# A change to a kernel

A Trainium2 kernel in raw Bass. Each change is traced through the code before it is run; then its result is given, and at the end why.

## The inputs

From the reference program:

~~~python
D_MODEL = 2048
BATCH = 1
SEQ = 512
DEPTH = 1
GRID_W = 64
ROPE_THETA = 10000.0
Q_BLOCK = 128
RMS_EPS = 1e-6
MLA_HEADS = 8
MLA_Q_RANK = 512
MLA_KV_RANK = 256
MLA_NOPE_DIM = 128
MLA_ROPE_DIM = 64
MLA_V_DIM = 128
GQA_HEADS = 8
GQA_KV_HEADS = 2
GQA_HEAD_DIM = 128
GQA_GROUP = GQA_HEADS // GQA_KV_HEADS
N_EXPERTS = 16
EC_CAPACITY = 2
EXPERT_FF = 1024
IN_WIDTHS = (
    MLA_Q_RANK,
    MLA_KV_RANK,
    MLA_ROPE_DIM,
    GQA_HEADS * GQA_HEAD_DIM,
    GQA_KV_HEADS * GQA_HEAD_DIM,
    GQA_KV_HEADS * GQA_HEAD_DIM,
    D_MODEL,
    D_MODEL,
)
IN_COLS = sum(IN_WIDTHS)
IN_SPLITS = tuple(int(s) for s in np.cumsum(IN_WIDTHS)[:-1])
kernel_name = "hybrid_mla_gqa_axial_ec_moe_encoder"
_drawn_inputs = setup_inputs
def setup_inputs(seed: int = 0) -> dict:
    key = jax.random.key(seed)
    ks = jax.random.split(key, 24)
    f32 = jnp.float32
    L = DEPTH
    def w(k, shape, fan_in):
        return jax.random.normal(k, shape, f32) * (fan_in ** -0.5)
    def gain(k, shape):
        return 1.0 + 0.02 * jax.random.normal(k, shape, f32)
    return {
        "x": jax.random.normal(ks[0], (BATCH, SEQ, D_MODEL), f32),
        "c": jax.random.normal(ks[1], (BATCH, D_MODEL), f32),
        "w_ada": w(ks[2], (L, D_MODEL, 6 * D_MODEL), D_MODEL),
        "b_ada": 0.02 * jax.random.normal(ks[3], (L, 6 * D_MODEL), f32),
        "g_mix": gain(ks[4], (L, D_MODEL)),
        "w_in": w(ks[5], (L, D_MODEL, IN_COLS), D_MODEL),
        "g_cq": gain(ks[6], (L, MLA_Q_RANK)),
        "g_ckv": gain(ks[7], (L, MLA_KV_RANK)),
        "w_uq": w(ks[8], (L, MLA_Q_RANK, MLA_HEADS * (MLA_NOPE_DIM + MLA_ROPE_DIM)), MLA_Q_RANK),
        "w_ukv": w(ks[9], (L, MLA_KV_RANK, MLA_HEADS * (MLA_NOPE_DIM + MLA_V_DIM)), MLA_KV_RANK),
        "g_qn": gain(ks[10], (L, GQA_HEAD_DIM)),
        "g_kn": gain(ks[11], (L, GQA_HEAD_DIM)),
        "w_br_a": w(ks[12], (L, MLA_HEADS * MLA_V_DIM, D_MODEL), MLA_HEADS * MLA_V_DIM),
        "w_br_b": w(ks[13], (L, GQA_HEADS * GQA_HEAD_DIM, D_MODEL), GQA_HEADS * GQA_HEAD_DIM),
        "w_out": w(ks[14], (L, D_MODEL, D_MODEL), D_MODEL),
        "g_ffn": gain(ks[15], (L, D_MODEL)),
        "w_router": w(ks[16], (L, D_MODEL, N_EXPERTS), D_MODEL),
        "w_e_gate": w(ks[17], (L, N_EXPERTS, D_MODEL, EXPERT_FF), D_MODEL),
        "w_e_up": w(ks[18], (L, N_EXPERTS, D_MODEL, EXPERT_FF), D_MODEL),
        "w_e_down": w(ks[19], (L, N_EXPERTS, EXPERT_FF, D_MODEL), EXPERT_FF),
        "g_final": gain(ks[20], (D_MODEL,)),
    }
def setup_inputs(seed=0):
    import zlib
    import numpy as np
    out = dict(_drawn_inputs(seed))
    spreads = {}
    factors = {'g_mix': 6.085,
     'g_cq': 8.0,
     'g_ckv': 8.0,
     'g_qn': 8.0,
     'g_kn': 7.905,
     'g_ffn': 2.917,
     'g_final': 2.875}
    for name, (base, spread) in spreads.items():
        noise = np.random.default_rng([zlib.crc32(name.encode()), seed]).standard_normal(out[name].shape)
        drawn = base * np.exp(spread * noise) if base else spread * noise
        out[name] = __import__('jax').numpy.asarray(drawn.astype(out[name].dtype))
    for name, factor in factors.items():
        out[name] = (out[name] * factor).astype(out[name].dtype)
    return out
~~~

## The kernel

This version passes the check below. Parts that the changes do not touch are left out, as marked.

~~~python
import math
from contextlib import ExitStack
import numpy as np
import concourse.bass as bass
from concourse import mybir
P = 128
D = 2048
S = 512
T = S // P
KD = D // P
QR, KVR, ROPE, DH = 512, 256, 64, 128
HM, HG, KVG = 8, 8, 2
LAT = QR + KVR + ROPE
GQ = (HG + 2 * KVG) * DH
NE, FF = 16, 1024
CAP = 2 * S // NE
W = 512
EPS = 1e-6
MLA_SCALE = float(DH + ROPE) ** -0.5
GQA_SCALE = float(DH) ** -0.5
NSTAGE, NSPLIT = 8, 2
ADA_W, NADA = 1024, 4
ADA_BLOCKS = 6 * D // ADA_W
ADA_FIRST = 4
AHEAD = 5
ADA_AT = [(0, 1), (2, 3, 4), (5, 6, 7), (8, 9), (10, 11), (12, 13), (14, 15), ()]
# ... lines 27 to 33 stand in the diff
N_EXP = N_OUT + 32
G_Z, G_GATE = 0, 20
G_BR = G_GATE + 32
G_OUT = G_BR + 32
G_EXP = G_OUT + 16
PAIRS = NE // 2
ROWS = 2
KG = KD // ROWS
DJ = ROWS // 2
EC, NSLOT = 6 * KG, 24 // ROWS
USES = EC // NSLOT
C_ID, C_FOLD, C_IOTA, C_QTAB = 0, 128, 192, 256
C_KC, C_KS, C_GC, C_GS, C_TRI, C_END = 768, 896, 1024, 1280, 1536, 1664
def shape_constants():
    half = ROPE // 2
    freqs = (np.float32(10000.0) ** (-np.arange(half, dtype=np.float32) / np.float32(half))).astype(np.float32)
    def tables(pos):
        a = pos.astype(np.float32)[:, None] * freqs[None, :]
        return np.cos(a).astype(np.float32), np.sin(a).astype(np.float32)
    t = np.arange(S)
    c1, s1 = tables(t)
    cr, sr = tables(t // 64)
    cc, sc = tables(t % 64)
    k = np.zeros((P, C_END), np.float32)
    k[:, C_ID:C_ID + P] = np.eye(P)
    k[:, C_FOLD:C_FOLD + 64] = np.concatenate([np.eye(64), np.eye(64)])
    k[:, C_IOTA:C_IOTA + 64] = np.arange(1, 65)[None, :]
    k[:, C_TRI:C_END] = np.triu(np.ones((P, P)))
    k[:, C_QTAB:C_QTAB + S] = np.concatenate([c1.T, c1.T, -s1.T, s1.T])
    def by_tile(a):
        return a.reshape(T, P, -1).transpose(1, 0, 2).reshape(P, -1)
    k[:, C_KC:C_KS] = by_tile(c1)
# ... lines 66 to 69 left out
def encoder_block(nc, x, c, w_ada, b_ada, g_mix, w_in, g_cq, g_ckv, w_uq, w_ukv, g_qn, g_kn,
                  w_br_a, w_br_b, w_out, g_ffn, w_router, w_e_gate, w_e_up, w_e_down, g_final,
                  consts, sig_gates, out):
# ... lines 73 to 77 left out
    w_ada_v = w_ada[0].rearrange("(k p) n -> p k n", p=P)
# ... lines 79 to 91 left out
    with ctx:
# ... lines 93 to 102 left out
        def at(region, offset, name, shape, dt=F32):
            size = 4 * math.prod(shape[1:])
            assert offset + size <= sizes[region], (name, offset, size)
            return nc.alloc_sbuf_tensor_at(name, shape, dt, offset=base[region] + offset)
        stage = at("ring", 0, "stage", [P, NSTAGE, 2, W])
        w_hi = at("ring", 32 * KB, "w_hi", [P, NSPLIT, 2, W], F32R)
        w_lo = at("ring", 40 * KB, "w_lo", [P, NSPLIT, 2, W], F32R)
        ada_tile = at("ada", 0, "ada_tile", [P, NADA, ADA_W])
        ada_acc = at("ada", 16 * KB, "ada_acc", [P, ADA_W])
        sil32 = at("ada", 16 * KB, "sil32", [P, KD, 32])
        zeros = at("ada", 18 * KB, "zeros", [P, W])
        sh_tile = at("B", 13 * KB, "sh_tile", [P, 4, ADA_W])
        sh_tiles = [sh_tile[:, i, :] for i in range(4)] + [ada_tile[:, i, :] for i in range(NADA)]
        sh_acc = [at("B", (29 + 4 * i) * KB, f"sh_acc{i}", [P, ADA_W]) for i in range(2)]
        sc_rows = at("B", 0, "sc_rows", [P, W])
        wq = at("ada", 0, "wq", [P, 2, 4, 256])
        wkv = at("ada", 8 * KB, "wkv", [P, 2, 2, 256])
        q_stage = at("ada", 0, "q_stage", [P, T, DH])
        k_stage = at("ada", 2 * KB, "k_stage", [P, T, DH])
        cqT = at("ada", 12 * KB, "cqT", [P, 4, S])
        gt_row = at("ada", 0, "gt_row", [P, D])
        sel = at("ada", 8 * KB, "sel", [P, T, 2, CAP])
        selT = at("ada", 10 * KB, "selT", [P, S], F32R)
        h2T = at("ada", 12 * KB, "h2T", [P, 2, S])
        w_rt = at("ada", 16 * KB, "w_rt", [P, KD, NE])
        tri = at("ada", 10 * KB, "tri", [P, P])
        over = at("ada", 10 * KB + 512, "over", [P, T, 2, NE])
        limits = at("ada", 11 * KB, "limits", [NE, 2, P])
        w_rta = at("ada", 18 * KB, "w_rta", [P, KD, NE])
        shiftT = at("ada", 17 * KB, "shiftT", [NE, P])
# ... lines 133 to 138 stand in the diff
        mT_lo = at("A", 32 * KB, "mT_lo", [P, KD, S], F32R)
        xgT = at("A", 0, "xgT", [P, KD, 2, CAP])
        heT = at("A", 8 * KB, "heT", [P, 8, P])
        sg = at("A", 12 * KB, "sg", [P, 2, W])
        y32 = [at("A", (16 + 2 * i) * KB, f"y32_{i}", [P, W]) for i in range(4)]
        y_lo = [at("A", (16 + 2 * i) * KB, f"y_lo_{i}", [P, W], F32R) for i in range(4)]
        y_hi = [at("A", (24 + 2 * i) * KB, f"y_hi_{i}", [P, W], F32R) for i in range(2)]
        diag1 = [at("A", (16 + 2 * i) * KB, f"diag1_{i}", [P, 4, P]) for i in range(4)]
        affT = at("A", 0, "affT", [64, S // 2])
        work = at("A", KB, "work", [64, 2, S // 2])
        top = at("A", 3 * KB, "top", [64, CAP])
        top_rev = at("A", 3 * KB + 256, "top_rev", [32, CAP])
        top_all = at("A", 3 * KB + 512, "top_all", [32, CAP])
        top_le = at("A", 3 * KB + 768, "top_le", [32, CAP])
        keep = at("A", 4 * KB, "keep", [P, T, NE])
        place = at("A", 4 * KB + 256, "place", [P, T, NE])
        room = at("A", 4 * KB + 512, "room", [P, NE])
        e_slot = [at("ring", 8 * i * KB, f"e_slot{i}", [P, ROWS, 2 * W]) for i in range(6)]
        e_slot += [at("AB", (29 + 8 * i) * KB, f"e_slot{6 + i}", [P, ROWS, 2 * W]) for i in range(5)]
        e_slot += [at("ada", 12 * KB, "e_slot11", [P, ROWS, 2 * W])]
        res = [at("A", 8 * i * KB, f"res{i}", [P, D]) for i in (0, 1, 6, 7)]
        x_sb = at("B", 0, "x_sb", [P, T, D])
        zc = at("B", 0, "zc", [P, T, LAT])
        zg = at("B", 13 * KB, "zg", [P, T, GQ])
        mT = at("B", 0, "mT", [P, KD, S])
        x1 = at("B", 5 * KB, "x1", [P, T, D])
        probs1 = at("B", 0, "probs1", [P, T, S])
# ... lines 166 to 203 left out
        ident = small("ident", [P, P])
        iota = small("iota", [P, 64])
        qtab = small("qtab", [P, S])
# ... lines 207 to 230 left out
        bank = [ctx.enter_context(nc.psum_tensor(f"bank{i}", [P, W], F32)) for i in range(8)]
# ... lines 232 to 236 left out
        consts_in, ident_in, rows_in = sem("consts_in"), sem("ident_in"), sem("rows_in")
        x_in = [sem(f"x_in{t}") for t in range(T)]
        cols_done, cols_ready, sigc_ready, siluc_ready = sem("cols_done"), sem("cols_ready"), sem("sigc_ready"), sem("siluc_ready")
        ada_full = [sem(f"ada_full{i}") for i in range(NADA)]
# ... lines 241 to 243 left out
        std_ready, rstd_ready, xn_ready = sem("std_ready"), sem("rstd_ready"), sem("xn_ready")
        xT_done, xT_act, xT_dve = sem("xT_done"), sem("xT_act"), sem("xT_dve")
        h32_ready, hT_hi_ready, hT_lo_ready = sem("h32_ready"), sem("hT_hi_ready"), sem("hT_lo_ready")
        sh_full = [sem(f"sh_full{i}") for i in range(4)]
        sc_used, sc_rows_ready, sc_col_done, sh_done = sem("sc_used"), sem("sc_rows_ready"), sem("sc_col_done"), sem("sh_done")
        cor_full = [sem(f"cor_full{i}") for i in range(NCOR)]
        sh32_ready, cor_used, cor_rows_ready, cor_done, cor_added = (
            sem("sh32_ready"), sem("cor_used"), sem("cor_rows_ready"), sem("cor_done"), sem("cor_added"))
        tab_in = sem("tab_in")
        zstd_ready, zr_ready, zpost_ready = sem("zstd_ready"), sem("zr_ready"), sem("zpost_ready")
        sig_out = [sem(f"sig_out{i}") for i in range(4)]
        pro_done, pro_ready = sem("pro_done"), sem("pro_ready")
        hw_full = [sem("hw_full0"), sem("hw_full1")]
        qn_done, qr_done, kn_done, v_done = sem("qn_done"), sem("qr_done"), sem("kn_done"), sem("v_done")
        qn_ready, qr_ready, kn_ready, v_ready = sem("qn_ready"), sem("qr_ready"), sem("kn_ready"), sem("v_ready")
        qs_ready, ks_ready = sem("qs_ready"), sem("ks_ready")
        s_done, nmax_ready, exp_done, p_ready = sem("s_done"), sem("nmax_ready"), sem("exp_done"), sem("p_ready")
        nmx_seq, rinv_seq = sem("nmx_seq"), sem("rinv_seq")
        pT_done, pT_ready, pv_done, o_hi, o_lo = sem("pT_done"), sem("pT_ready"), sem("pv_done"), sem("o_hi"), sem("o_lo")
        sg_full = [sem("sg_full0"), sem("sg_full1")]
        diag_ready, row_done, row_ready = sem("diag_ready"), sem("row_done"), sem("row_ready")
        mT_ready, m_hi, m_lo, x1_in, x1_ready = sem("mT_ready"), sem("m_hi"), sem("m_lo"), sem("x1_in"), sem("x1_ready")
        sq2_seq, shift_done, shift_ready, wrta_ready, h2T_act = (
            sem("sq2_seq"), sem("shift_done"), sem("shift_ready"), sem("wrta_ready"), sem("h2T_act"))
        choice_ready, choice_done = sem("choice_ready"), sem("choice_done")
        wr_in, std2_ready, rstd2_ready, xn2_ready = sem("wr_in"), sem("std2_ready"), sem("rstd2_ready"), sem("xn2_ready")
        h2T_done, h2T_ready, logit_done = sem("h2T_done"), sem("h2T_ready"), sem("logit_done")
        lsub_ready, lexp_ready, aff_ready, affT_done = sem("lsub_ready"), sem("lexp_ready"), sem("aff_ready"), sem("affT_done")
        e_full = [sem(f"e_full{i}") for i in range(NSLOT)]
        e_used = sem("e_used")
        sel_ready, selT_done, selT_ready, val_done, val_ready = sem("sel_ready"), sem("selT_done"), sem("selT_ready"), sem("val_done"), sem("val_ready")
        gather_done, xg_ready, sgm_ready, silu_ready, he_ready = (
            sem("gather_done"), sem("xg_ready"), sem("sgm_ready"), sem("silu_ready"), sem("he_ready"))
        tr_done, heT_ready = sem("tr_done"), sem("heT_ready")
        y32_ready, yhi_ready, ylo_ready = sem("y32_ready"), sem("yhi_ready"), sem("ylo_ready")
# ... lines 279 to 290 stand in the diff
            if b < 3:
                eng.wait_ge(acc_done, 3 * blk + b + 1)
            else:
                eng.wait_ge(chunk_used, n_end + NSPLIT)
        @block.sync
        def _(sp):
            def load_chunk(n, c, src):
                sp.wait_ge(lo_ready, n + 1)
                width = src.shape[2]
                sp.dma_start(stage[:, c % NSTAGE, :, 0:width], src).then_inc(stage_full[c % NSTAGE], 16)
            def load_ada(m, k, r):
                sp.wait_ge(ada_done, m + 1)
                sp.dma_start(ada_tile[:, k % NADA, :], w_ada_v[:, k, ds(r * ADA_W, ADA_W)]).then_inc(ada_full[k % NADA], 16)
            for row, n, src in ((32, 16, c[0]), (0, 16, g_mix[0]), (16, 16, g_ffn[0]), (48, 4, g_cq[0]), (52, 2, g_ckv[0])):
                sp.dma_start(prow[row:row + n, :], src.rearrange("(k p) -> k p", p=P)).then_inc(rows_in, 16)
            sp.dma_start(brow[:, :], b_ada[0].rearrange("(k p) -> k p", p=P)).then_inc(rows_in, 16)
            sp.dma_start(ffn_rows[0:KG, :, :], g_ffn[0].rearrange("(k p j) -> k p j", p=P, j=ROWS)).then_inc(rows_in, 16)
            sp.dma_start(ffn_rows[KG:3 * KG, :, :], b_ada[0, 3 * D:5 * D].rearrange("(k p j) -> k p j", p=P, j=ROWS)).then_inc(rows_in, 16)
# ... lines 309 to 326 stand in the diff
                    sh_count[0] += 1
                    if m == 0:
                        sp.wait_ge(xT_done, 16)
                    if m >= KD + 8:
                        sp.wait_ge(sh_done, m - 7)
                    elif m >= KD + 4:
                        sp.wait_ge(sc_used, 32)
                    elif m >= 4:
                        sp.wait_ge(sh_done, m - 3)
                    i, full, _ = shift_slot(m)
                    sp.dma_start(sh_tiles[i], w_ada_v[:, m % KD, ADA_W * (m // KD):ADA_W * (m // KD + 1)]).then_inc(full, 16)
            def load_latent(n):
                c8, col, width = n // 2, QR * (n % 2), (QR, KVW)[n % 2]
                load_chunk(N_Z + n, n, w_in_v[:, 2 * c8:2 * c8 + 2, col:col + width])
# ... lines 341 to 350 stand in the diff
                load_shift(1)
                load_scale(2)
                load_latent(4 * q - 1)
                load_shift(1)
                load_scale(4)
                load_latent(4 * q)
                load_shift(1)
                load_latent(4 * q + 1)
                load_shift(2)
            load_latent(14)
            load_shift(2)
            load_latent(15)
            load_shift(3)
            for n, shifts in ((16, 3), (17, 3), (18, 3), (19, 3), (20, 0), (21, 0), (22, 0), (23, 0)):
                load_gqa(n)
                load_shift(shifts)
            for c8 in range(8):
                load_gqa(24 + c8)
                half, u = c8 // 4, c8 % 4
                if c8 < NCOR:
                    sp.wait_ge(hT_lo_ready, 2 * KD)
                else:
                    sp.wait_ge(cor_used, c8 - NCOR + 1)
                sp.dma_start(cor_tile[c8 % NCOR][:, :, :], w_in_v[:, 4 * u:4 * u + 4, HALF * half:HALF * (half + 1)])\
                    .then_inc(cor_full[c8 % NCOR], 16)
            def load_ada_at(r, c8):
                for k in ADA_AT[c8]:
# ... lines 378 to 413 left out
            sp.wait_ge(ada_done, NADA + KD * (ADA_BLOCKS - ADA_FIRST))
# ... lines 415 to 439 left out
            sp.dma_start(tri[:, :], consts[:, C_TRI:C_END]).then_inc(wr_in, 16)
# ... lines 441 to 446 left out
            def load_expert_chunk(p, c, last_pair):
                stage_of, g, e = c // (2 * KG), c % (2 * KG) // 2, c % 2
                slot = e_slot[c % NSLOT]
                if stage_of == 2 and last_pair and g < KG // 2:
                    rows = slice(g % 2 * ROWS, (g % 2 + 1) * ROWS)
                    dst, src = slot[:, :, :], w_down_last_v[g // 2, 2 * p + e, :, rows, 0:2 * W]
                elif stage_of == 2 and last_pair:
                    jd, u = 2 + (g - KG // 2) // 2, g % 2
                    dst = slot[:, :, :].rearrange("p j (i n) -> p (j i) n", n=W)
                    src = w_down_last_v[u, 2 * p + e, :, :, jd * W:(jd + 1) * W]
                else:
                    src = (w_gate_v, w_up_v, w_down_v)[stage_of][g][:, ds(2 * p + e, 1), :]
                    dst = slot[:, :, :].rearrange("p j n -> p (j n)").unsqueeze(1)
                sp.dma_start(dst, src).then_inc(e_full[c % NSLOT], 16)
# ... lines 461 to 487 left out
        def _(pe):
            mm = nc.tensor.matmul
# ... lines 490 to 492 left out
            nc.tensor.transpose(bank[5][:, 0:54], prow[:, :], ident[0:54, 0:54])
            nc.tensor.transpose(bank[5][:, 64:160], brow[:, :], ident[0:96, 0:96])
            for j in range(ROWS):
                last = nc.tensor.transpose(bank[5][:, 160 + 3 * KG * j:160 + 3 * KG * (j + 1)], ffn_rows[:, :, j], ident[0:3 * KG, 0:3 * KG])
            last.then_inc(cols_done, 1)
            def ada_columns(i, done, count, ada_acc=ada_acc, by_rows=False):
                ada_rows = ada_acc[:, :].rearrange("q (k p j) -> q k p j", p=P, j=ROWS)
                pe.wait_ge(done, count)
                pe.wait_ge(ada_col_ready, i + 1)
                for i in range(8):
                    piece = ada_rows[:, i // ROWS, :, i % ROWS] if by_rows else ada_acc[:, i * P:(i + 1) * P]
                    last = mm(bank[7][:, i:i + 1], piece, ones[:, 0:1], start=True, stop=True)
                last.then_inc(ada_col_done, 1)
            def shift_columns(half):
                ada_columns(half, sh_done, KD * (half + 1), sh_acc[half])
            def later_columns(r, by_rows=False):
                ada_columns(r - 2, ada_done, KD * (r - ADA_FIRST + 1) + NADA, by_rows=by_rows)
            def dense_block(n0, g0, chunks, k0, act_hi, act_lo, weights_stationary, ready=None, ready_from=0, before=None, free_from=None):
                for cc in range(chunks):
                    if before is not None:
                        before(cc)
                    if ready is not None:
                        pe.wait_ge(ready, ready_from + 2 * cc + 2)
                    pe.wait_ge(hi_ready, n0 + cc + 1)
                    s = (k0 // 2 + cc) % NSPLIT
                    for b in range(4):
                        if cc == 0:
                            pe.wait_ge(acc_free, (g0 if free_from is None else free_from) + b + 1)
                        passes = [(act_hi, w_hi), (act_lo, w_hi), (act_hi, w_lo)]
                        for i, (a, w) in enumerate(passes):
                            if b == 0 and i == 2:
                                pe.wait_ge(lo_ready, n0 + cc + 1 + NSTAGE)
                            for kk in range(2):
                                first = cc == 0 and i == 0 and kk == 0
                                end = cc == chunks - 1 and i == 2 and kk == 1
                                k = 2 * cc + kk + k0
                                if weights_stationary:
                                    last = mm(bank[b][:, :], w[:, s, kk, b * P:(b + 1) * P], a[:, k, :], start=first, stop=end)
                                else:
                                    last = mm(bank[b][:, :], a[:, k, b * P:(b + 1) * P], w[:, s, kk, :], start=first, stop=end)
                        if b == 3:
# ... lines 534 to 558 stand in the diff
                for i in range(4):
                    last = mm(bank[7][:, i:i + 1], sc_rows[:, i * P:(i + 1) * P], ones[:, 0:1], start=True, stop=True)
                last.then_inc(sc_col_done, 1)
            def latent_chunk(n, between):
                cc, second = n // 2, n % 2
                pe.wait_ge(hT_lo_ready, 2 * cc + 2)
                pe.wait_ge(hi_ready, N_Z + n + 1)
                s = n % NSPLIT
                for b in range(4):
                    if b == 2:
                        between()
                    if not second:
                        parts = [(bank[b][:, :], 0, W)]
                    elif b < 3:
                        parts = [(bank[4 + b][:, 0:KVW], 0, KVW)]
                    else:
                        parts = [(bank[4][:, KVW:W], 0, W - KVW), (bank[5][:, KVW:2 * KVW + KVW - W], W - KVW, KVW)]
                    for i, (a, w) in enumerate([(hT_hi, w_hi), (hT_lo, w_hi), (hT_hi, w_lo)]):
                        if b == 0 and i == 2:
                            pe.wait_ge(lo_ready, N_Z + n + 1 + NSTAGE)
                        for kk in range(2):
                            first = cc == 0 and i == 0 and kk == 0 and not (second and b != 2)
                            end = cc == 7 and i == 2 and kk == 1 and not (second and b < 2)
                            for acc, w0, w1 in parts:
                                last = mm(acc, a[:, 2 * cc + kk, b * P:(b + 1) * P], w[:, s, kk, w0:w1], start=first, stop=end)
                    if b == 3:
# ... lines 585 to 597 stand in the diff
                    shift_columns(0)
                def between():
                    if q < 3:
                        for v in ((0,), (1,), (2, 3), ())[u]:
                            scale_unit(q + 1, v)
                latent_chunk(n, between)
            def shift_ahead(cc):
                if cc == 3:
                    shift_columns(1)
            def correction(cc):
                half, u = cc // 4, cc % 4
                if cc == 0:
                    pe.wait_ge(sh32_ready, 2)
                    pe.wait_ge(acc_free, 12)
                pe.wait_ge(cor_full[cc % NCOR], 16 * (cc // NCOR) + 16)
                for j in range(4):
                    last = mm(bank[4 + half][32 * j:32 * j + 32, 0:HALF], sh32[:, 4 * u + j, :], cor_tile[cc % NCOR][:, j, :],
                              start=u == 0, stop=u == 3)
                last.then_inc(cor_used, 1)
            def correction_rows(cc):
                if cc == 0:
                    pe.wait_ge(cor_rows_ready, 2)
                    for half, b in ((0, 6), (1, 4)):
                        mm(bank[b][:, 0:HALF], ones[:, :], cor_rows[:, half, :], start=True, stop=True).then_inc(cor_done, 1)
            dense_block(N_Z + 16, G_Z + 8, 8, 0, hT_hi, hT_lo, False, ready=hT_lo_ready, ready_from=KD, before=shift_ahead, free_from=G_Z + 4)
            dense_block(N_Z + 24, G_Z + 12, 8, 0, hT_hi, hT_lo, False, before=correction)
            dense_block(N_Z + 32, G_Z + 16, 8, 0, hT_hi, hT_lo, False, before=correction_rows)
# ... lines 625 to 634 left out
            for i in range(7):
                if i >= 4:
                    pe.wait_ge(pro_ready, i - 3)
                for t in range(T):
                    src = kr2[:, t, :] if i == 6 else zc[:, t, i * P:(i + 1) * P]
                    last = nc.tensor.transpose(bank[4 + i % 4][:, t * P:(t + 1) * P], src, ident[:, :])
                last.then_inc(pro_done, 1)
            def project_mla(H, b, use):
                pe.wait_ge(hw_full[b], 64 * use)
                pe.wait_ge(v_ready, H + 1)
                for k in range(4):
                    last = mm(bank[5][:, :], wq[:, b, k, P:2 * P], cqT[:, k, :], start=k == 0, stop=k == 3)
                last.then_inc(qr_done, 1)
                pe.wait_ge(o_lo, H + 1)
                for k in range(4):
                    last = mm(bank[4][:, :], wq[:, b, k, 0:P], cqT[:, k, :], start=k == 0, stop=k == 3)
                last.then_inc(qn_done, 1)
                pe.wait_ge(qr_ready, H + 1)
                for t in range(T):
                    for k in range(2):
                        last = mm(bank[5][:, t * P:(t + 1) * P], ckvT[:, k, t * P:(t + 1) * P], wkv[:, b, k, P:2 * P],
# ... lines 656 to 658 left out
                for k in range(2):
                    last = mm(bank[4][:, :], wkv[:, b, k, 0:P], ckvT[:, k, :], start=k == 0, stop=k == 1)
                last.then_inc(kn_done, 1)
            def scores_mla(H):
                for qb in range(4):
                    pe.wait_ge(exp_done, 4 * H + qb + 1)
                    mm(bank[qb][:, :], qr[:, qb * P:(qb + 1) * P], krT[:, :], start=True, stop=False)
                    if qb == 0:
                        pe.wait_ge(kn_ready, H + 1)
                    mm(bank[qb][:, :], qn[:, qb * P:(qb + 1) * P], kn[:, :], start=False, stop=True).then_inc(s_done, 1)
            def attend(Hp, b):
                pe.wait_ge(p_ready, Hp + 1)
                def times_v(kt):
# ... lines 672 to 674 left out
                    mm(bank[4][:, :], v_sb[:, b, kt, :], pT[:, kt % 2, :], start=kt == 0, stop=kt == 3).then_inc(pv_done, 1)
                for kt in range(4):
                    pe.wait_ge(pT_ready, 4 * Hp + kt + 1)
                    for qb in range(4):
                        last = nc.tensor.transpose(bank[6 + kt % 2][:, qb * P:(qb + 1) * P],
                                                   probs[b][:, qb, kt * P:(kt + 1) * P], ident[:, :])
# ... lines 681 to 694 left out
            def transpose_q(H):
                pe.wait_ge(qs_ready, H - HM + 1)
                for t in range(T):
                    last = nc.tensor.transpose(bank[5][:, t * P:(t + 1) * P], q_stage[:, t, :], ident[:, :])
# ... lines 699 to 704 left out
            with pe.Fori(0, 2) as n:
                for g in range(4):
                    H = 4 * n + g + HM
                    if g == 0:
                        pe.wait_ge(ks_ready, n + 1)
                        pe.wait_ge(o_lo, H + 1)
                        for t in range(T):
                            last = nc.tensor.transpose(bank[4][:, t * P:(t + 1) * P], k_stage[:, t, :], ident[:, :])
# ... lines 713 to 715 left out
                    for qb in range(4):
                        pe.wait_ge(exp_done, 4 * H + qb + 1)
                        mm(bank[qb][:, :], qn[:, qb * P:(qb + 1) * P], kn[:, :], start=True, stop=True).then_inc(s_done, 1)
# ... lines 719 to 723 left out
            def gate_row(q, diag):
                pe.wait_ge(diag_ready, q + 1)
                mm(bank[5][:, :], ones[:, :], diag[:, :, :], start=True, stop=True).then_inc(row_done, 1)
# ... lines 727 to 731 left out
            def transpose_x1(jb, i):
# ... lines 733 to 741 left out
                for t in range(T):
                    x1_rows = x1[:, t, :].rearrange("q (k p j) -> q k p j", p=P, j=ROWS)
                    last = nc.tensor.transpose(bank[4 + i % 2][:, t * P:(t + 1) * P], x1_rows[:, k // ROWS, :, k % ROWS], ident[:, :])
                last.then_inc(h2T_done, 1)
            def logits(jb, i):
                k = 4 * jb + i
                if k == 0:
                    pe.wait_ge(wrta_ready, 1)
                    mm(bank[6][:, 0:T * NE], ident[:, :], zcol[:, :], start=True, stop=False)
# ... lines 751 to 756 left out
                for t in range(T):
                    last = mm(bank[6][:, t * NE:(t + 1) * NE], h2T[:, i % 2, t * P:(t + 1) * P], w_rta[:, k, :],
# ... lines 759 to 770 left out
            for k in range(KD):
                last = mm(bank[7][0:NE, 0:1], w_rt[:, k, :], modcol[:, 48 + k:49 + k], start=k == 0, stop=k == KD - 1)
# ... lines 773 to 775 left out
            mm(bank[7][:, 64:64 + NE], shiftT[:, :], ident[0:NE, 0:NE], start=True, stop=True).then_inc(shift_done, 1)
# ... lines 777 to 783 left out
            def keep_warm(n):
                for _ in range(n):
                    mm(bank[6][:, :], ones[:, :], diag1[0][:, :, :], start=True, stop=True)
            pe.wait_ge(aff_ready, 1)
            for i in range(2):
                last = nc.tensor.transpose(bank[4][0:64, i * P:(i + 1) * P], aff[:, 2 * i:2 * i + 2, :], ident[:, :])
            last.then_inc(affT_done, 1)
            pe.wait_ge(acc_free, G_EXP + 4)
            for q in range(4):
                pe.wait_ge(diag_ready, 5 + q)
                mm(bank[q][:, :], ones[:, :], diag1[q][:, :, :], start=True, stop=True).then_inc(row_done, 1)
            pe.wait_ge(choice_ready, 1)
            keep_warm(2)
            for i in range(2):
                pe.wait_ge(choice_ready, i + 2)
                nc.tensor.transpose(bank[5 + 2 * i][:, 0:NE], limits[:, i, :], ident[0:NE, 0:NE]).then_inc(choice_done, 1)
            pe.wait_ge(choice_ready, 5)
            mm(bank[4][:, 0:P], tri[:, :], over[:, :, :, :], start=True, stop=False)
            for n in range(1, T):
                last = mm(bank[4][:, 2 * NE * n:P], ones[:, :], over[:, 0:T - n, :, :], start=False, stop=n == T - 1)
            last.then_inc(choice_done, 1)
            keep_warm(2)
            def gather(b, u):
                for i in range(4):
                    for t in range(T):
                        last = mm(bank[b][:, i * P:(i + 1) * P], xn[:, t, (4 * u + i) * P:(4 * u + i + 1) * P],
                                  sel[:, t, :, :], start=t == 0, stop=t == T - 1)
                last.then_inc(gather_done, 1)
            def gather_two(g):
                if g >= 4:
                    pe.wait_ge(xg_ready, g - 3)
                for i in range(ROWS):
                    for t in range(T):
                        last = mm(bank[4 + g % 4][:, i * P:(i + 1) * P], xn[:, t, (ROWS * g + i) * P:(ROWS * g + i + 1) * P],
                                  sel[:, t, :, :], start=t == 0, stop=t == T - 1)
                last.then_inc(gather_done, 1)
            def scatter(p, jd):
                pe.wait_ge(ylo_ready, 4 * p + jd + 1)
                for t in range(T):
                    if jd > 0:
                        pe.wait_ge(scat_added, 16 * p + 4 * (jd - 1) + t + 1)
                    mm(bank[4 + t][:, :], selT[:, t * P:(t + 1) * P], y_hi[jd % 2][:, :], start=True, stop=False)
                    mm(bank[4 + t][:, :], selT[:, t * P:(t + 1) * P], y_lo[jd][:, :], start=False, stop=True)\
# ... lines 827 to 830 left out
            def up_chunks(p, c, b0, g):
                chunks_full(p, c)
                for j in range(ROWS):
                    k = ROWS * g + j
                    for h in range(2):
                        for e in range(2):
                            last = mm(bank[b0 + h][64 * e:64 * e + 64, :], xgT[:, k, e, :],
                                      e_slot[(c + e) % NSLOT][:, j, h * W:(h + 1) * W], start=k == 0, stop=k == KD - 1)
                last.then_inc(e_used, 2)
            def down_chunks(p, c, g):
                chunks_full(p, c)
                for j in range(DJ):
                    k = DJ * g + j
                    for h in range(4):
                        for e in range(2):
                            last = mm(bank[h][64 * e:64 * e + 64, :], heT[:, k, 64 * e:64 * e + 64],
                                      e_slot[(c + e) % NSLOT][:, 2 * j + h // 2, h % 2 * W:(h % 2 + 1) * W], start=k == 0, stop=k == 7)
                last.then_inc(e_used, 2)
            def down_half_chunks(p, c, m):
                chunks_full(p, c)
                for j in range(ROWS):
                    k = ROWS * m + j
                    for h in range(2):
                        for e in range(2):
                            last = mm(bank[h][64 * e:64 * e + 64, :], heT[:, k, 64 * e:64 * e + 64],
                                      e_slot[(c + e) % NSLOT][:, j, h * W:(h + 1) * W], start=k == 0, stop=k == 7)
                last.then_inc(e_used, 2)
            def down_quarter_chunks(p, c, jd, u):
                chunks_full(p, c)
                for i in range(2 * ROWS):
                    k = 2 * ROWS * u + i
                    for e in range(2):
                        last = mm(bank[jd][64 * e:64 * e + 64, :], heT[:, k, 64 * e:64 * e + 64],
                                  e_slot[(c + e) % NSLOT][:, i // 2, i % 2 * W:(i % 2 + 1) * W], start=k == 0, stop=k == 7)
                last.then_inc(e_used, 2)
            def pe_pair(p, first, last_pair):
# ... lines 867 to 880 left out
                for g in range(KG):
# ... lines 882 to 884 left out
                    if ROWS * (g + 1) == 4:
# ... lines 886 to 889 left out
                        for t in range(T):
                            last = nc.tensor.transpose(bank[4][:, t * P:(t + 1) * P], sel[:, t, :, :], ident[:, :])
                        last.then_inc(selT_done, 1)
                        for t in range(T):
                            last = mm(bank[5][:, 0:2], sel[:, t, :, :], aff[:, t, ds(2 * p, 2)], start=t == 0, stop=t == T - 1)
# ... lines 895 to 900 left out
                for h in range(2):
# ... lines 902 to 904 left out
                    for f in range(4):
                        last = nc.tensor.transpose(bank[6 + h][:, f * P:(f + 1) * P], he_rows[:, f // dj, :, f % dj], ident[:, :])
# ... lines 907 to 921 left out
                    for i in range(4):
                        down_quarter_chunks(p, 5 * KG + 2 * i, 2 + i // 2, i % 2)
                        if i < 3:
                            scatter(p, i)
            pe.wait_ge(sel_ready, 1)
            pe.wait_ge(xn2_ready, T)
            for g in range(2):
                gather_two(g)
            pe_pair(0, True, False)
            with pe.Fori(1, PAIRS - 1) as p:
                pe_pair(p, False, False)
            pe_pair(PAIRS - 1, False, True)
            pe.wait_ge(y32_ready, 4 * PAIRS)
            for t in range(T):
                pe.wait_ge(scat_added, 16 * (PAIRS - 1) + 8 + t + 1)
                mm(bank[4 + t][:, :], selT[:, t * P:(t + 1) * P].bitcast(F32), y32[3][:, :], start=True, stop=True).then_inc(scat_done, 1)
        @block.scalar
        def _(act):
            A = nc.scalar.activation
            def hi(n, c, width=W):
                act.wait_ge(stage_full[c % NSTAGE], 2 * (n - c % NSTAGE) + 16)
                act.wait_ge(chunk_used, n + 1)
                A(w_hi[:, c % NSPLIT, :, 0:width], stage[:, c % NSTAGE, :, 0:width], ACT.Copy).then_inc(hi_ready, 1)
            def load_table(function):
                A(unused[:, :], ones[:, 0:1], function)
            act.sem_inc(acc_free, 4)
            act.sem_inc(exp_done, 4)
# ... lines 949 to 954 stand in the diff
                    A(xT[:, 4 * i:4 * i + 4, t * P:(t + 1) * P], bank[i][:, :].rearrange("p (k q) -> p k q", k=4), ACT.Copy).then_inc(xT_act, 1)
            for t in range(T):
                act.wait_ge(x_in[t], 16)
                if t:
                    act.wait_ge(act_seq, t)
                A(junk[:, :], x_sb[:, t, :], ACT.Square, accum_out=ssq[:, t:t + 1]).then_inc(act_seq, 1)
                act.wait_ge(act_seq, t + 1)
                A(rstd[:, t:t + 1], ssq[:, t:t + 1], ACT.Sqrt, bias=eps_c[:, :], scale=1.0 / D).then_inc(std_ready, 1)
                if t:
                    transposed_x(t - 1)
            transposed_x(T - 1)
            def scaled_hi(q):
                act.wait_ge(a1_ready, q + 1)
                if q == 0:
                    act.wait_ge(xT_act, 8)
                    act.wait_ge(xT_dve, 8)
                for k in range(4 * q, 4 * q + 4):
                    A(hT_hi[:, k, :], xT[:, k, :], ACT.Copy, scale=a1[:, k:k + 1]).then_inc(hT_hi_ready, 1)
            def shifted_hi(k):
                act.wait_ge(ada_col_ready, 2 + k // 8)
                act.wait_ge(hT_lo_ready, k + 1)
                A(xT[:, k, :], xT[:, k, :], ACT.Identity, scale=a1[:, k:k + 1], bias=modcol[:, k:k + 1]).then_inc(h32_ready, 1)
                act.wait_ge(h32_ready, k + 1)
                act.wait_ge(chunk_used, N_Z + k // 2 * 2 + 2 + NSPLIT)
                A(hT_hi[:, k, :], xT[:, k, :], ACT.Copy).then_inc(hT_hi_ready, 1)
            def latent_hi(n):
                hi(N_Z + n, n, (QR, KVW)[n % 2])
# ... lines 982 to 1003 left out
            def latent_squares(col, size, stat, first):
                for t in range(T):
                    act.wait_ge(act_seq, first + t)
                    A(zjunk[:, 0:size], zc[:, t, col:col + size], ACT.Square, accum_out=zssq[:, stat, t:t + 1]).then_inc(act_seq, 1)
# ... lines 1008 to 1032 left out
            def gate_block(j, first):
                for cc in range(2, 8):
# ... lines 1035 to 1037 left out
                    if first and cc == 6:
                        act.wait_ge(act_seq, 4 + 8 + 48)
                        A(zr[:, 0:12, :], zssq[:, 0:12, :], ACT.Sqrt, bias=eps_c[:, :], scale=1.0 / DH)
                        A(zr[:, 12, :], zssq[:, 12, :], ACT.Sqrt, bias=eps_c[:, :], scale=1.0 / QR)
                        A(zr[:, 13, :], zssq[:, 13, :], ACT.Sqrt, bias=eps_c[:, :], scale=1.0 / KVR).then_inc(zstd_ready, 1)
# ... lines 1043 to 1139 left out
            load_table(ACT.Sqrt)
# ... lines 1141 to 1147 left out
            A(rstd[:, 8:12], ssq[:, 4:8], ACT.Sqrt, bias=eps_c[:, :], scale=1.0 / D).then_inc(std2_ready, 1)
# ... lines 1149 to 1151 left out
            load_table(ACT.Exp)
# ... lines 1153 to 1187 left out
            def final_std(t):
                act.wait_ge(std3_ready, t + 1)
                A(ssq[:, 12 + t:13 + t], ssq[:, 8 + t:9 + t], ACT.Sqrt, bias=eps_c[:, :], scale=1.0 / D).then_inc(rstd3_ready, 1)
# ... lines 1191 to 1221 left out
            load_table(ACT.Sqrt)
# ... lines 1223 to 1229 left out
        def _(dve):
# ... lines 1231 to 1241 left out
            dve.sem_inc(ada_done, NADA)
# ... lines 1243 to 1250 left out
            V.memset(sil32[:, :, :], 0.0)
            V.memset(zeros[:, :], 0.0)
# ... lines 1253 to 1256 left out
            V.tensor_copy(pcol[:, :], bank[5][:, 0:54]).then_inc(cols_ready, 1)
            V.tensor_copy(bcol[:, :], bank[5][:, 64:160]).then_inc(cols_ready, 1)
            dve.wait_ge(cols_ready, 2)
            ffn_cols = bank[5][:, 160:160 + 3 * KD].rearrange("p (j s k) -> p s k j", j=ROWS, s=3)
            V.tensor_copy(pcol[:, 16:32].rearrange("p (k j) -> p k j", j=ROWS), ffn_cols[:, 0, :, :]).then_inc(cols_ready, 1)
            V.tensor_copy(bcol[:, 48:80].rearrange("p (s k j) -> p s k j", s=2, j=ROWS), ffn_cols[:, 1:3, :, :]).then_inc(cols_ready, 1)
            dve.wait_ge(cols_ready, 4)
# ... lines 1264 to 1266 left out
            V.tensor_copy(sil32[:, :, 0:1], siluc[:, :].unsqueeze(2)).then_inc(siluc_ready, 1)
            def transposed_x(t):
                for i in range(2, 4):
                    dve.wait_ge(xT_done, 4 * t + i + 1)
                    V.tensor_copy(xT[:, 4 * i:4 * i + 4, t * P:(t + 1) * P], bank[i][:, :].rearrange("p (k q) -> p k q", k=4)).then_inc(xT_dve, 1)
            for t in range(T):
# ... lines 1273 to 1275 left out
                V.tensor_scalar(x_sb[:, t, :], x_sb[:, t, :], rstd[:, 4 + t:5 + t], None, ALU.mult).then_inc(xn_ready, 1)
# ... lines 1277 to 1279 left out
            def shift_steps(n):
                for _ in range(n):
# ... lines 1282 to 1284 left out
                    i, full, count = shift_slot(m)
                    dve.wait_ge(full, count)
# ... lines 1287 to 1293 left out
            def ada_step(k, r):
                m = KD * (r - ADA_FIRST) + k
                dve.wait_ge(ada_full[k % NADA], 16 * (SC_USES + 4 * (r - ADA_FIRST) + k // NADA + 1))
                if k == 0:
                    dve.wait_ge(ada_col_done, r - 1)
                    V.tensor_scalar(ada_acc[:, :], ada_tile[:, 0, :], siluc[:, 0:1], None, ALU.mult).then_inc(ada_done, 1)
                else:
                    dve.wait_ge(ada_done, m + NADA)
                    V.scalar_tensor_tensor(ada_acc[:, :], ada_tile[:, k % NADA, :], siluc[:, k:k + 1], ada_acc[:, :],
# ... lines 1303 to 1306 left out
            def scale_rows(q):
                dve.wait_ge(sc_used, 8 * q + 8)
# ... lines 1309 to 1414 left out
            def qr_rotate(H):
                dve.wait_ge(qr_done, H + 1)
                V.tensor_tensor(qr[:, :], bank[5][:, :], qtab[:, :], ALU.mult).then_inc(qr_ready, 1)
# ... lines 1418 to 1459 left out
            def gate_diag(col, dst):
                V.tensor_tensor(dst[:, :, :], ident[:, :].unsqueeze(1).broadcast_to([P, 4, P]),
                                modcol[:, ds(col, 4)].unsqueeze(2).broadcast_to([P, 4, P]), ALU.mult).then_inc(diag_ready, 1)
# ... lines 1463 to 1594 left out
            def select(p):
                for t in range(T):
                    last = V.tensor_tensor(sel[:, t, :, :], iota[:, :].unsqueeze(1).broadcast_to([P, 2, CAP]),
# ... lines 1598 to 1680 left out
        def _(pool):
# ... lines 1682 to 1689 left out
            loads = [(rope_kc[:, :, :], consts[:, C_KC:C_KS]), (rope_ks[:, :, :], consts[:, C_KS:C_GC]),
                     (rope_gc[:, :, :, :], consts[:, C_GC:C_GS]), (rope_gs[:, :, :, :], consts[:, C_GS:C_TRI])]
            for dst, src in loads[:2]:
                pool.dma_start(dst, src.rearrange("p (t f) -> p t f", t=T)).then_inc(tab_in, 16)
            for dst, src in loads[2:]:
                pool.dma_start(dst, src.rearrange("p (t h f) -> p t h f", t=T, h=2)).then_inc(tab_in, 16)
# ... lines 1696 to 1749 left out
            for q in range(4):
                G.tensor_tensor(diag1[q][:, :, :], ident[:, :].unsqueeze(1).broadcast_to([P, 4, P]),
# ... lines 1752 to 1774 left out
~~~

## The check

Each version is built for the chip and then run in the instruction-level simulator with its race detector on. The run must end, and the outputs must be finite and agree with the reference within bounds. A version can fail by a data race, a semaphore race, a deadlock, NaN or inf, wrong values, a read of memory that it has not written, or a refusal by the build. The simulator fills memory that was never written with NaN and refuses most reads of bytes that still belong to an earlier tile. The race detector takes semaphore waits and drains, with what follows from them, as order. Queue order serves between TensorE's matmuls and transposes, except in the row-tile case below; on another engine it does not order a compute instruction's write after an earlier compute instruction's read, whatever the distance. It also counts as data races, when nothing orders them, two engines on one PSUM bank and 32-partition quadrant, reads included; two matmuls from different row tiles of one tiling mode into one bank and quadrant; and two Pool instructions in which different Q7 cores both read or both write the same 16 partitions, the cores being counted from each operand's start partition. A wait on an engine's compute instruction covers its earlier compute instructions. Most reads of SBUF or PSUM bytes last written under another tensor's name are refused, padding included.

## Change 1, to the kernel above

~~~diff
--- before.py
+++ after.py
@@ -27,7 +27,7 @@
 KVW = KVR + ROPE
 HALF = (QR + KVW) // 2
 NCOR = 3
-SC_USES = 32 // NADA + 2
+SC_USES = 24 // NADA + 2
 N_Z, N_GATE = 0, 40
 N_BR = N_GATE + 64
 N_OUT = N_BR + 32
@@ -133,6 +133,7 @@
         shift_row = at("ada", 17 * KB + 512, "shift_row", [P, NE])
         hT_hi = at("A", 0, "hT_hi", [P, KD, S], F32R)
         hT_lo = at("A", 32 * KB, "hT_lo", [P, KD, S], F32R)
+        first_scale = at("A", 0, "first_scale", [P, 8, ADA_W])
         oT_hi = at("A", 0, "oT_hi", [P, KD, S], F32R)
         oT_lo = at("A", 32 * KB, "oT_lo", [P, KD, S], F32R)
         mT_hi = at("A", 0, "mT_hi", [P, KD, S], F32R)
@@ -279,12 +280,16 @@
         scat_done, scat_added = sem("scat_done"), sem("scat_added")
         gf_in, std3_ready, rstd3_ready, res_ready = sem("gf_in"), sem("std3_ready"), sem("rstd3_ready"), sem("res_ready")
         stored = sem("stored")
+        def scale_slot(m):
+            if m < 8:
+                return first_scale[:, m, :], sh_full[m // 2], 32
+            return ada_tile[:, m % NADA, :], ada_full[m % NADA], 16 * ((m - 8) // NADA) + 16
         def shift_slot(m):
             if m < KD:
-                return m % 4, sh_full[m % 4], 16 * (m // 4) + 16
+                return m % 4, sh_full[m % 4], 16 * (m // 4) + 48
             turn, i = (m - KD) // 8, (m - KD) % 8
             if i < 4:
-                return i, sh_full[i], 16 * (KD // 4 + turn) + 16
+                return i, sh_full[i], 16 * (KD // 4 + turn) + 48
             return i, ada_full[i - 4], 16 * (SC_USES - 2 + turn) + 16
         block = ctx.enter_context(nc.Block())
         def wait_bank(eng, blk, b, n_end):
@@ -309,18 +314,16 @@
             sp.dma_start(ident[:, :], consts[:, C_ID:C_FOLD]).then_inc(ident_in, 16)
             for t in range(T):
                 sp.dma_start(x_sb[:, t, :], x_v[:, t, :]).then_inc(x_in[t], 16)
-            for dst, a, b in ((iota, C_IOTA, C_QTAB), (qtab, C_QTAB, C_KC)):
-                sp.dma_start(dst[:, :], consts[:, a:b]).then_inc(consts_in, 16)
             sc_count, sh_count = [0], [0]
             def load_scale(n):
                 for _ in range(n):
                     m = sc_count[0]
                     sc_count[0] += 1
-                    if m >= NADA:
+                    if m >= 8 + NADA:
                         sp.wait_ge(sc_used, m - NADA + 1)
                     k, col = 2 * (m % 8), D + W * (m // 8)
-                    sp.dma_start(ada_tile[:, m % NADA, :].rearrange("p (k n) -> p k n", k=2), w_ada_v[:, k:k + 2, col:col + W])\
-                        .then_inc(ada_full[m % NADA], 16)
+                    tile, full, _ = scale_slot(m)
+                    sp.dma_start(tile.rearrange("p (k n) -> p k n", k=2), w_ada_v[:, k:k + 2, col:col + W]).then_inc(full, 16)
             def load_shift(n):
                 for _ in range(n):
                     m = sh_count[0]
@@ -341,10 +344,11 @@
             def load_gqa(n):
                 j, c8 = (n - 16) // 8, n % 8
                 load_chunk(N_Z + n, n, w_in_v[:, 2 * c8:2 * c8 + 2, LAT + W * j:LAT + W * (j + 1)])
-            load_scale(6)
+            load_scale(8)
             load_latent(0)
             load_latent(1)
-            load_scale(2)
+            for dst, a, b in ((iota, C_IOTA, C_QTAB), (qtab, C_QTAB, C_KC)):
+                sp.dma_start(dst[:, :], consts[:, a:b]).then_inc(consts_in, 16)
             for q in range(1, 4):
                 load_scale(2)
                 load_latent(4 * q - 2)
@@ -534,25 +538,15 @@
                             last.then_inc(chunk_used, 1)
                         elif cc == chunks - 1:
                             last.then_inc(acc_done, 1)
-            for t in range(T):
-                pe.wait_ge(xn_ready, t + 1)
-                for i in range(4):
-                    if t:
-                        pe.wait_ge((xT_act, xT_dve)[i // 2], 2 * (t - 1) + i % 2 + 1)
-                    for kk in range(4):
-                        k = 4 * i + kk
-                        last = nc.tensor.transpose(bank[i][:, kk * P:(kk + 1) * P], x_sb[:, t, k * P:(k + 1) * P], ident[:, :])
-                    last.then_inc(xT_done, 1)
-            pe.wait_ge(consts_in, 16 * 2)
             def scale_unit(q, u):
                 m = 8 * q + 2 * u
                 if u == 0:
                     pe.wait_ge(siluc_ready, 2)
                 for j in range(4):
+                    tile, full, count = scale_slot(m + j // 2)
                     if j % 2 == 0:
-                        pe.wait_ge(ada_full[(m + j // 2) % NADA], 16 * ((m + j // 2) // NADA) + 16)
-                    tile = ada_tile[:, (m + j // 2) % NADA, j % 2 * W:(j % 2 + 1) * W]
-                    last = mm(bank[7][32 * j:32 * j + 32, :], sil32[:, 4 * u + j, :], tile, start=u == 0, stop=u == 3)
+                        pe.wait_ge(full, count)
+                    last = mm(bank[7][32 * j:32 * j + 32, :], sil32[:, 4 * u + j, :], tile[:, j % 2 * W:(j % 2 + 1) * W], start=u == 0, stop=u == 3)
                 last.then_inc(sc_used, 2)
             def scale_columns(q):
                 pe.wait_ge(sc_rows_ready, q + 1)
@@ -585,13 +579,28 @@
                         last.then_inc(chunk_used, 1)
                     elif cc == 7:
                         last.then_inc(acc_done, 1)
-            for b in (4, 5):
-                mm(bank[b][:, :], ident[:, :], zeros[:, :], start=True, stop=False)
-            for u in range(4):
+            for t in range(T):
+                pe.wait_ge(xn_ready, t + 1)
+                for i in range(4):
+                    if t:
+                        pe.wait_ge((xT_act, xT_dve)[i // 2], 2 * (t - 1) + i % 2 + 1)
+                    for kk in range(4):
+                        k = 4 * i + kk
+                        last = nc.tensor.transpose(bank[i][:, kk * P:(kk + 1) * P], x_sb[:, t, k * P:(k + 1) * P], ident[:, :])
+                    last.then_inc(xT_done, 1)
+                if t == 0:
+                    pe.wait_ge(cols_ready, 4)
+                    for b in (4, 5):
+                        mm(bank[b][:, :], ident[:, :], zeros[:, :], start=True, stop=False)
+                if t == 2:
+                    scale_unit(0, 0)
+            for u in range(1, 4):
                 scale_unit(0, u)
             scale_columns(0)
             for n in range(16):
                 q, u = n // 4, n % 4
+                if n == 8:
+                    pe.wait_ge(consts_in, 16 * 2)
                 if q < 3 and u == 3:
                     scale_columns(q + 1)
                 if n == 14:
@@ -949,6 +958,7 @@
             act.sem_inc(v_ready, 1)
             act.wait_ge(cols_ready, 2)
             A(siluc[:, :], pcol[:, 32:48], ACT.Sigmoid).then_inc(sigc_ready, 1)
+            load_table(ACT.Sqrt)
             def transposed_x(t):
                 for i in range(2):
                     act.wait_ge(xT_done, 4 * t + i + 1)
~~~

### Trace

1. The diff, hunk by hunk.
 - `SC_USES` goes from 32 // 4 + 2 = 10 to 24 // 4 + 2 = 8; it feeds the `ada_full` counts.
 - New tile `first_scale`, region A, offset 0, 8 × 4 KB = 32 KB per partition, over `hT_hi`.
 - New `scale_slot`: scale loads 0 to 7 use `first_scale` and `sh_full[m // 2]`, count 32; later ones use `ada_tile` and `ada_full`. `shift_slot` counts on `sh_full` rise by 32.
 - SP: the iota and qtab loads move later; `load_scale` waits only from m = 12.
 - SP: `load_scale(8)` comes first, then latents 0 and 1, then the constants.
 - PE: `scale_unit` takes tile, semaphore and count from `scale_slot`.
 - PE: the x transposes move after the helper definitions; the zero matmuls on banks 4 and 5 come at t = 0 behind `cols_ready` 4; `scale_unit(0, 0)` runs at t = 2; the `consts_in` wait moves to n = 8.
 - ACT: one added `load_table(ACT.Sqrt)`.

2. `ada_full` counts. Scale loads 8 to 31 are 24, six per slot. Load 8 gives slot 0 count 16*0+16 = 16; load 28 gives 16*5+16 = 96. The first shift load sharing the slot (m = 20, i = 4) waits for 16*(8−2+0)+16 = 112, the seventh load; turn 1 gives 128. `ada_step` with k = 0 at the first later block expects 16*(8+0+0+1) = 144, the ninth load. Six plus two plus one agrees.

3. Reuse of `ada_tile`. Load 12 waits `sc_used` ≥ 9. Quarter 0 gives 8 and unit (1,0), which reads loads 8 and 9, takes it to 10. Load 14 waits 11, met at 12 by unit (1,1), which read loads 10 and 11. Load 31 waits 28, met once unit (3,1), loads 26 and 27, completes. Closed.

4. Can SP and PE block each other? SP order: scale 0–7, latents 0, 1, constants, scale 8, 9, latent 2, shift 0 (waits `xT_done` 16), scale 10, 11, latent 3, shift 1, scale 12–15. PE's t = 2 unit needs only `sh_full[0]` = 32 from loads issued first, so `xT_done` 16 is reached. Units (1,0) and (1,1) run inside latents 0 and 1 on loads 8 to 11, releasing loads 12 to 15, which latent 2 needs. No cycle appears here.

5. Moved zero matmuls. They write banks 4 and 5 after `cols_ready` 4; DVE's last two increments come from copies out of bank 5, so bank 5 is free. `zeros` is memset by DVE ahead of those copies, and a wait on an engine's compute instruction covers its earlier compute instructions. `sil32` is covered by `siluc_ready` 2 in the u = 0 unit. Bank 7 is not touched by the transposes, which use banks 0 to 3. Closed.

6. `first_scale` and `hT_hi`. `scaled_hi(0)` overwrites bytes 0 to 8 KB after `a1_ready` 1. PE's `scale_columns(0)` waits on rows that DVE takes after `sc_used` 8, so all four units have read the eight tiles; the chain from the columns to `a1_ready` is in left-out lines. Whether another tile of region A is live at the start is likewise not printed. Nothing shown conflicts.

7. `load_table(ACT.Sqrt)` only reads `ones` and writes `unused`, as the other calls do; the line that fills `ones` is left out. The `consts_in` wait still precedes latent chunk 8 on PE, ahead of all printed users of `iota` and `qtab`.

8. Shared use of `sh_full`. Contributors to `sh_full[1]`: scale 2 (+16), scale 3 (+16), shift 1 (+16), then shift 5. Unit (0,1) has m = 2 and executes `pe.wait_ge(full, count)` with `sh_full[1]` ≥ 32, meaning scale 2 and 3. Shift 1's DVE wait is 16*0+48 = 48, needing all three. Question: can shift 1's increment arrive before PE passes the 32?

9. First `sh_full[0]`. Unit (0,0) waits 32 at t = 2, before the t = 3 transposes on the PE queue. Shift 0 is issued after `xT_done` ≥ 16, the last t = 3 transpose. So that wait was already passed when shift 0's +16 can begin. Closed for slot 0.

10. Now `sh_full[1]`. `for u in range(1, 4): scale_unit(0, u)` sits after the whole t loop. `xT_done` 16 therefore says nothing about unit (0,1). After shift 0, SP issues scale 10 and 11 (m < 12, no wait), latent 3 (`lo_ready` ≥ 4, within the stage count of 8 that `lo_ready` starts from, as `n0 + cc + 1 + NSTAGE` shows), then shift 1. For m = 1, `load_shift` meets none of its branches: not m == 0, not m ≥ 4. No SP wait asks for completion of scale 2 or 3, nor for PE having passed its wait.

11. Does the queue order help? All three DMAs come from SP, but the Trainium skill's DMA page states that completion is not FIFO per issuing engine, and that the engines a DMA uses, up to sixteen, each post their own +1. Its warning fits exactly: two DMAs in flight on one semaphore let a later one's early engine completions fill the count. Some engines may have posted three increments while another has posted one, and 32 is reached with part of scale 3 missing. Unit (0,1) would then read unlanded bytes of `first_scale[:, 3, :]`.

12. `sh_full[2]` and `sh_full[3]`. Shift 2 comes after scale 12 to 15, which wait `sc_used` ≥ 9 and more, past quarter 0. Those waits are ordered, and so is shift 3. Only slot 1 is open. The old code never had this: each later load on a slot waited for the earlier one's consumer (`sh_done`, m − 3, or m − 7 from m = 24).

13. Weighing. Counts, slot reuse, banks and progress close on printed lines. The open place is the `sh_full[1]` ≥ 32 wait, which shift 1's unordered +16 can help meet. It lacks order on every schedule, so a detector of semaphore races should report it whatever the timing; the stale read behind it depends on timing. The forecast is a semaphore race.

Verdict before the run: it fails with a semaphore race (chance of passing: 7 in 100).

### Result

The version failed with a semaphore race.

~~~text
SemaphoreRace: SP (I-231) increments semaphore 145:sh_full1 from 32 to 48 and is not ordered after PE (I-1613)'s wait for it >= 32, which can be met by SP (I-209) (incremented it to 16), SP (I-210) (incremented it to 32) and also by SP (I-210) (incremented it to 32) and this update: on hardware the wait may pass after either.
~~~

## Trying a fix

Steps 10 and 11 found this fault. SP I-209 and I-210 are scale loads 2 and 3, PE I-1613 waits in `scale_unit(0, 1)` for `sh_full1` ≥ 32, and I-231 is shift load 1, raising it from 32 to 48. SP needs an order after that wait.

~~~diff
--- before.py
+++ after.py
@@ -331,4 +331,6 @@
                     if m == 0:
                         sp.wait_ge(xT_done, 16)
+                    if m == 1:
+                        sp.wait_ge(sc_used, 4)
                     if m >= KD + 8:
                         sp.wait_ge(sh_done, m - 7)
~~~

`sc_used` reaches 4 only when `scale_unit(0, 1)` completes, behind its wait for 32, so shift 1 is ordered. That unit needs only scale loads 2 and 3, issued earlier, and the x transposes, so no cycle arises. Slots 0, 2 and 3 already have `xT_done` 16 or `sc_used` ≥ 9 in front. Counts and space stay unchanged. The main risk is a hidden fault where `first_scale` meets other users of region A in left-out lines. Chance of passing: 86 in 100.

The patched version passed the check.

The run confirms that the wait for `sc_used` ≥ 4 orders shift load 1 and that the check finds no second fault; the patched version was not run on a chip. It cures the fault and gives up the overlap of shift load 1 with unit (0,1). The forecast's "needs only scale loads 2 and 3" is too narrow: unit (0,0), ahead on PE's queue, also needs scale loads 0 and 1 and `siluc_ready` 2.

## Why change 1 failed

The rule settles the case without timing: an increment that could help meet a wait for at least a count must be ordered after that wait, or after the increments that it counted. Before the change the first scale loads were counted on `ada_full`, with reuse held back by `sc_used`, and `sh_full` counted shift loads alone.

A chip could read unlanded bytes of `first_scale`; by the Trainium skill's DMA page that is harm, though dependent on timing (not run).

The trace in hindsight. The forecast was right, and for the real cause. Steps 8 to 11 decided it, and they hold. The recount agrees: `ada_full` 112, 128 and 144; load 31 waiting for 28; shift 1's own wait at 48. The result confirms slot 1; slots 0, 2 and 3 rest on the printed waits, and the patched version passed with them unchanged. Steps 6 and 7 leaned on left-out lines (the chain to `a1_ready`, other tenants of region A, the filling of `ones`), and step 10 inferred that `lo_ready` starts at 8. The patched version keeps those lines unchanged.

To carry over. When DMA loads of a second kind are counted on an existing semaphore, check for each slot that the consumer's wait for the earlier loads has passed, or that those loads are known to have landed, before the next load is issued; a wait that covers the first slot's consumer need not cover the second's.
